# A change to a kernel

A Trainium2 kernel in Tile for eight cores. Each change is traced through the code before it is run; then its result is given, and at the end why.

## The inputs

From the reference program:

~~~python
D_MODEL = 1024
BATCH = 1
SEQ = 256
DEPTH = 2
HEAD_DIM = 64
RET_HEADS = 4
RET_DIM = RET_HEADS * HEAD_DIM
SSD_HEADS = 8
SSD_HEAD_DIM = 64
SSD_INNER = SSD_HEADS * SSD_HEAD_DIM
SSD_GROUPS = 2
SSD_STATE = 64
SSD_CONV = 4
SSD_CONV_DIM = SSD_INNER + 2 * SSD_GROUPS * SSD_STATE
SB_HEADS = 4
SB_DIM = SB_HEADS * HEAD_DIM
D_MIX = RET_DIM + SSD_INNER + SB_DIM
IN_SPLITS = (RET_DIM, RET_DIM, RET_DIM, RET_DIM, SSD_INNER, SSD_CONV_DIM, SSD_HEADS, SB_DIM, SB_DIM, SB_DIM)
D_IN = 4 * RET_DIM + SSD_INNER + SSD_CONV_DIM + SSD_HEADS + 3 * SB_DIM
CHUNK = 128
Q_BLOCK = 128
D_FF = 3584
N_EXPERTS = 8
TOP_K = 2
ROPE_BASE = 10000.0
EPS = 1e-6
N_DENSE = (DEPTH + 1) // 2
N_MOE = DEPTH // 2
kernel_name = 'hybrid_retention_ssd_stickbreaking_moe'
_drawn_inputs = setup_float32
def setup_float32(seed: int = 0) -> dict:
    key = jax.random.key(0)
    ks = jax.random.split(key, 20)
    f32 = jnp.float32
    nrm = lambda k, shape, fan: jax.random.normal(k, shape, f32) * (fan ** -0.5)
    gain = lambda k, shape: 1.0 + 0.02 * jax.random.normal(k, shape, f32)
    dt = jnp.exp(jax.random.uniform(ks[6], (DEPTH, SSD_HEADS), f32) * (math.log(0.1) - math.log(0.001)) + math.log(0.001))
    return {
        'x': jax.random.normal(ks[0], (BATCH, SEQ, D_MODEL), f32),
        'norm1_w': gain(ks[1], (DEPTH, D_MODEL)),
        'w_in': nrm(ks[2], (DEPTH, D_MODEL, D_IN), D_MODEL),
        'ret_norm_w': gain(ks[3], (DEPTH, RET_DIM)),
        'ssd_conv_w': nrm(ks[4], (DEPTH, SSD_CONV, SSD_CONV_DIM), SSD_CONV),
        'ssd_conv_b': 0.01 * jax.random.normal(ks[5], (DEPTH, SSD_CONV_DIM), f32),
        'ssd_dt_bias': dt + jnp.log(-jnp.expm1(-dt)),
        'ssd_a_log': jnp.log(jax.random.uniform(ks[7], (DEPTH, SSD_HEADS), f32, 1.0, 16.0)),
        'ssd_d': gain(ks[8], (DEPTH, SSD_HEADS)),
        'ssd_norm_w': gain(ks[9], (DEPTH, SSD_INNER)),
        'w_out': nrm(ks[10], (DEPTH, D_MIX, D_MODEL), D_MIX),
        'norm2_w': gain(ks[11], (DEPTH, D_MODEL)),
        'ffn_w_gate': nrm(ks[12], (N_DENSE, D_MODEL, D_FF), D_MODEL),
        'ffn_w_up': nrm(ks[13], (N_DENSE, D_MODEL, D_FF), D_MODEL),
        'ffn_w_down': nrm(ks[14], (N_DENSE, D_FF, D_MODEL), D_FF),
        'moe_router': nrm(ks[15], (N_MOE, D_MODEL, N_EXPERTS), D_MODEL),
        'moe_w_gate': nrm(ks[16], (N_MOE, N_EXPERTS, D_MODEL, D_FF), D_MODEL),
        'moe_w_up': nrm(ks[17], (N_MOE, N_EXPERTS, D_MODEL, D_FF), D_MODEL),
        'moe_w_down': nrm(ks[18], (N_MOE, N_EXPERTS, D_FF, D_MODEL), D_FF),
        'final_norm_w': gain(ks[19], (D_MODEL,)),
    }
def setup_float32(seed=0):
    import zlib
    import numpy as np
    out = dict(_drawn_inputs(seed))
    spreads = {}
    factors = {'ret_norm_w': 3.046, 'ssd_conv_b': 3.13, 'ssd_d': 3.156, 'final_norm_w': 2.837}
    for name, (base, spread) in spreads.items():
        noise = np.random.default_rng([zlib.crc32(name.encode()), seed]).standard_normal(out[name].shape)
        drawn = base * np.exp(spread * noise) if base else spread * noise
        out[name] = jnp.asarray(drawn.astype(out[name].dtype))
    for name, factor in factors.items():
        out[name] = (out[name] * factor).astype(out[name].dtype)
    return out
def setup_inputs():
    return {k: jnp.asarray(v).astype(jnp.bfloat16) for k, v in setup_float32(0).items()}
~~~

## The kernel

This version passes the check below. Parts that the changes do not touch are left out, as marked.

~~~python
import ml_dtypes
import numpy as np
import concourse.bass as bass
from concourse import mybir
AF = mybir.ActivationFunctionType
OP = mybir.AluOpType
AX = mybir.AxisListType
BF = mybir.dt.bfloat16
F32 = mybir.dt.float32
I32 = mybir.dt.int32
EIGHT = ("core_a", "core_b", "hbm")
EPS = 1e-6
NEG = -1e30
CAP = 128
NBUF = 14
EXPLN = "natural_log_exp_and_others"
SILU = "silu_and_others"
def input_shard_spec():
    return {
        "norm2_w": (None, EIGHT),
        "ret_norm_w": (None, ("core_a", "core_b")),
        "ssd_dt_bias": (None, EIGHT),
# ... lines 23 to 44 left out
    ident = np.eye(128, dtype=np.float32)
# ... lines 46 to 67 left out
def kernel(tc, ins, outs):
# ... lines 69 to 71 left out
    NB = bt_np.shape[2]
# ... lines 73 to 77 left out
    blk = pid % 2
    grp = pid // 4
    with tc.sbuf_pool(name="cst", bufs=1) as cst, tc.sbuf_pool(name="wbig", bufs=1) as wb, \
            tc.sbuf_pool(name="wk", bufs=1) as wk, tc.psum_pool(name="ps", bufs=1) as pp:
        TAGS = {"A": 4, "B": 2, "C": 1, "W": 1}
        cyc = [0]
        def ps(cols=512, dt=F32, tag=None):
            if tag is None:
                tag = "AAAABBC"[cyc[0] % 7]
                cyc[0] += 1
            return pp.tile([128, cols], dt, name="ps" + tag, tag=tag, bufs=TAGS[tag])
        def wt(shape, dt, name, tag=None, bufs=1):
            return wk.tile(shape, dt, name=name, tag=tag or name, bufs=bufs)
        def cs(shape, dt, name, tag=None):
            return cst.tile(shape, dt, name=name, tag=tag or name, bufs=1)
        def PRE(name):
            tc.keep_in_program_order(nc.scalar.preload_act_table_set(name))
# ... lines 95 to 100 left out
        bt = cs([128, NB], BF, "bt")
        nc.scalar.dma_start(out=bt[:], in_=bt_d[bass.ds(pid, 1)].rearrange("o p f -> p (o f)"))
        PRE(EXPLN)
        w_in = ins["w_in"]
        WD = [[], []]
        def load_win(l):
            src = w_in[l].rearrange("(k p) e -> p k e", p=128)
            wa = wb.tile([128, 2, 8, 256], BF, name=f"wa_{l}", tag="wbuf", bufs=NBUF)
            wc = wb.tile([128, 4096], BF, name=f"wc_{l}", tag="wbuf", bufs=NBUF)
# ... lines 110 to 114 left out
            def ld(dst, src_):
                rec(e.dma_start(out=dst, in_=src_))
            ld(wv[:, :, 128:129], src[:, :, bass.ds(2304 + pid, 1)])
            ld(wv[:, :, 0:64], src[:, :, bass.ds(512 + 64 * hq, 64)])
            ld(wv[:, :, 64:128], src[:, :, bass.ds(2824 + 64 * hq, 64)])
            ld(w1[:, :, 192:256], src[:, :, bass.ds(1536 + 64 * pid, 64)])
            ld(w1[:, :, 128:192], src[:, :, bass.ds(2176 + 64 * grp, 64)])
            ld(w1[:, :, 0:64], src[:, :, bass.ds(2048 + 64 * grp, 64)])
            ld(w1[:, :, 64:128], src[:, :, bass.ds(1024 + 64 * pid, 64)])
            ld(wqk[:, :, 128:192], src[:, :, bass.ds(256 + 64 * hq, 64)])
            ld(wqk[:, :, 0:64], src[:, :, bass.ds(64 * hq, 64)])
            ld(w7[:, :, 64:128], src[:, :, bass.ds(2312 + 64 * hq, 64)])
            ld(w7[:, :, 128:192], src[:, :, bass.ds(2568 + 64 * hq, 64)])
            ld(w7[:, :, 0:64], src[:, :, bass.ds(768 + 64 * hq, 64)])
            for a in (0, 128):
                nc.gpsimd.tensor_copy(wqk[:, :, a + 64:a + 96], wqk[:, :, a + 32:a + 64])
# ... lines 131 to 134 left out
        cvw, cvb = ins["ssd_conv_w"], ins["ssd_conv_b"]
        for (c0, r0, off) in ((64, 23, 64 * pid), (0, 23, 640 + 64 * grp), (0, 13, 512 + 64 * grp)):
            nc.gpsimd.dma_start(out=st_[r0:r0 + 8, c0:c0 + 64], in_=cvw[:, :, bass.ds(off, 64)].rearrange("l k c -> (l k) c"))
            nc.gpsimd.dma_start(out=st_[r0 + 8:r0 + 10, c0:c0 + 64], in_=cvb[:, bass.ds(off, 64)])
        sc_b = cs([128, 3, 2], BF, "sc_b")
        for k, nm in enumerate(("ssd_dt_bias", "ssd_a_log", "ssd_d")):
            nc.gpsimd.dma_start(out=sc_b[:, k, :], in_=ins[nm][:, :].rearrange("l o -> (l o)").partition_broadcast(128))
        W = [load_win(0)]
        ftb = cs([128, 512], F32, "ftb")
        nc.scalar.dma_start(out=ftb[:], in_=ft_d[bass.ds(pid, 1)].rearrange("o p f -> p (o f)"))
        dec, trig = ftb[:, 0:256], ftb[:, 256:512]
        identb = idb[:]
# ... lines 147 to 150 left out
        nc.vector.tensor_copy(f4[:], bt[:, 0:512])
        ident, kkm, triu, negtri = f4[:, 0:128], f4[:, 128:256], f4[:, 256:384], f4[:, 384:512]
        iota = cs([128, 128], F32, "iota")
        nc.gpsimd.tensor_copy(iota[:], iotab)
# ... lines 155 to 170 left out
        def load_wout(l):
            wo = cs([128, 8, 128], BF, f"wo_{l}")
            s = ins["w_out"][l]
            nc.sync.dma_start(out=wo[64:128, :, :], in_=s[256:768, :].rearrange("(r p) d -> p r d", p=64))
            nc.sync.dma_start(out=wo[0:64, 0:4, :], in_=s[0:256, :].rearrange("(r p) d -> p r d", p=64))
            nc.sync.dma_start(out=wo[0:64, 4:8, :], in_=s[768:1024, :].rearrange("(r p) d -> p r d", p=64))
            return wo
        def load_gu(tag, src, cols):
            t = wb.tile([128, 8, 512], BF, name=tag, tag="wbuf", bufs=NBUF)
            s = src.rearrange("(k p) f -> p k f", p=128)
            for hf in range(2):
                PF.append(nc.sync.dma_start(out=t[:, 4 * hf:4 * hf + 4, 0:cols], in_=s[:, 4 * hf:4 * hf + 4, 0:cols]))
            return t
        def load_dn(src, rows):
            t = wb.tile([128, 4, 1024], BF, name="wd", tag="wbuf", bufs=NBUF)
            nf = rows // 128
            for hf in range(2):
                a, b = 2 * hf, min(2 * hf + 2, nf)
                if b > a:
                    PF.append(nc.sync.dma_start(out=t[:, a:b, :], in_=src[a * 128:b * 128, :].rearrange("(f p) d -> p f d", p=128)))
            if rows % 128:
                PF.append(nc.sync.dma_start(out=t[0:rows % 128, nf, :], in_=src[nf * 128:rows, :]))
            return t
# ... lines 194 to 196 left out
        nc.sync.dma_start(out=stl[1:3, :], in_=ins["norm2_w"][:, :])
        nc.sync.dma_start(out=stl[0:1, :], in_=ins["norm1_w"][1:2, bass.ds(128 * pid, 128)])
        WO = [load_wout(0)]
        PF = []
        FG = load_gu("wg", ins["ffn_w_gate"][0], 448)
        nc.sync.dma_start(out=FG[:, :, 448:512], in_=ins["ffn_w_up"][0].rearrange("(k p) f -> p k f", p=128)[:, :, 384:448])
        FU = load_gu("wu", ins["ffn_w_up"][0], 384)
        FD0 = len(PF)
        FD = load_dn(ins["ffn_w_down"][0], 448)
        FD1 = len(PF)
        WO.append(load_wout(1))
        MG, MU, MD = [], [], []
# ... lines 209 to 221 left out
        SYNC = mybir.DependencyInfo(mybir.DependencyClass.Sync, mybir.DependencyReason.DATA)
        nxt = [FD1]
        def gate(dmas, ins_):
            for d in dmas:
                tc.add_manual_dep(d.ins, ins_.ins.name, SYNC, reason="load window")
        def window(n, ins_):
            gate(PF[nxt[0]:nxt[0] + n], ins_)
            nxt[0] += n
        pw = ps(tag="W")
        wmt = cs([128, 512], BF, "wmt")
        nc.vector.memset(wmt[:], 0.0)
        def warm(n):
            for _ in range(n):
                i = nc.tensor.matmul(pw[:, 0:512], lhsT=identb, rhs=wmt[:], start=True, stop=True)
                tc.keep_in_program_order(i)
        def pow_rstd(out, in_):
            nc.scalar.activation(out, in_, AF.Ln, bias=epsb[0:out.shape[0], :])
            nc.scalar.activation(out, out, AF.Exp, scale=-0.5)
        def bcast(rstd, n, tag, ptag=None):
            p = ps(tag=ptag)
            for i in range(n):
                nc.tensor.matmul(p[:, i * 128:(i + 1) * 128], lhsT=rstd[:, i:i + 1].to_broadcast([128, 128]),
                                 rhs=ident, start=True, stop=True)
            sb = wt([128, n * 128], F32, tag)
            nc.scalar.copy(sb[:], p[:, 0:n * 128])
            return sb
        def sigm(e, x):
            nc.scalar.activation(e, x, AF.Exp, scale=-1.0)
            nc.scalar.activation(e, e, AF.Ln, bias=1.0)
            nc.scalar.activation(e, e, AF.Exp, scale=-1.0)
# ... lines 252 to 257 left out
        xn_ = [0]
        def exchange(out_t, in_t, a2a=False):
            kw = {"rearrange": "R p S f -> S p R f"} if a2a else {"repeat": "R p f -> S p R f"}
            xn_[0] += 1
            with tc.collective(replica_groups=G8, shared_outs=[out_t], sems=1, stream=f"x{xn_[0]}") as cc:
                (r,) = cc.sems
                inc = cc.remote_dma_broadcast_einops(out_t, in_t, remote_sem=r, **kw)
                cc.wait_inc(r, inc, acquire=[out_t])
        def stats(gat, c0, n):
            v = gat[:, :, c0:c0 + 4].bitcast(F32)
            ss = wt([128, 2], F32, f"ss{n}")
            nc.vector.tensor_reduce(out=ss[:], in_=v.rearrange("p r b -> p b r"), op=OP.add, axis=AX.X)
            rs = wt([128, 2], F32, f"rs{n}")
            pow_rstd(rs[:], ss[:])
            return rs
        def ssq_pay(sq, scale_col, lo, hi, dst, ptag=None):
            p = ps(tag=ptag)
            for b in range(2):
                nc.tensor.matmul(p[:, b:b + 1], lhsT=sq[lo:hi, b * 128:(b + 1) * 128], rhs=scale_col[lo:hi, :], start=True, stop=True)
            return nc.vector.tensor_copy(dst, p[:, 0:2])
        warm(6)
        rs0 = wt([128, 2], F32, "rs0")
        ms0 = wt([128, 2], F32, "ms0")
        junk = wt([128, 1024], BF, "junk", "J2")
        for b in range(2):
            nc.scalar.activation(junk[:], xtok[:, b, :], AF.Square, scale=1.0 / 32, accum_out=ms0[:, b:b + 1])
        pow_rstd(rs0[:], ms0[:])
        pn1 = ps(1024, BF)
        nc.tensor.transpose(pn1[:, 0:8], stn[:, :], identb[0:8, 0:8])
        n1f = cs([128, 8], F32, "n1f")
        nc.vector.tensor_copy(n1f[:], pn1[:, 0:8])
        xT0 = wt([128, 8, 260], BF, "xT0", "E2")
        for k in range(8):
            p = ps(1024, BF)
# ... lines 292 to 294 left out
        pprm = ps(1024, BF)
        nc.tensor.transpose(pprm[:, 0:64], st_[:, :], identb[0:64, 0:64])
        prm = cs([128, 64], F32, "prm")
        nc.vector.tensor_copy(prm[:], pprm[:, 0:64])
        prl = cs([128, 5], F32, "prl")
        n1o, n2o, hw = prl[:, 0:1], prl[:, 1:3], prl[:, 3:5]
        sc = cs([128, 3, 2], F32, "sc")
        nc.vector.tensor_copy(sc[:], sc_b[:])
        aneg = cs([128, 2], F32, "aneg")
        nc.scalar.activation(aneg[:], sc[:, 1, :], AF.Exp)
        nc.vector.tensor_scalar(out=aneg[:], in0=aneg[:], scalar1=-1.0, scalar2=None, op0=OP.mult)
        dg1, dg2, dgd = [], [], []
        def diags(l, e):
            d2 = cs([128, 4, 128], BF, f"dg2_{l}")
            d1 = cs([64, 4, 64], BF, f"dg1_{l}")
            dd = cs([128, 64], BF, f"dgd_{l}")
            for k in range(4):
                e.tensor_scalar(out=d2[:, k, :], in0=identb, scalar1=prm[:, 23 + 4 * l + k:24 + 4 * l + k], scalar2=None, op0=OP.mult)
            for k in range(4):
                e.tensor_scalar(out=d1[:, k, :], in0=identb[0:64, 0:64], scalar1=prm[0:64, 13 + 4 * l + k:14 + 4 * l + k], scalar2=None, op0=OP.mult)
            e.tensor_scalar(out=dd[64:128, :], in0=identb[64:128, 64:128], scalar1=sc[64:128, 2, l:l + 1], scalar2=None, op0=OP.mult)
            dg1.append(d1)
            dg2.append(d2)
            dgd.append(dd)
        diags(0, nc.vector)
        ncb1 = cs([128, 2, 2], F32, "ncb1")
        nc.vector.tensor_scalar(out=ncb1[:, 0, :], in0=prm[:, 21:23], scalar1=-1.0, scalar2=None, op0=OP.mult)
        nc.vector.tensor_scalar(out=ncb1[:, 1, :], in0=prm[:, 31:33], scalar1=-1.0, scalar2=None, op0=OP.mult)
        xres = wt([128, 256], F32, "xres")
        p = ps(1024, BF)
        for b in range(2):
            nc.tensor.transpose(p[:, b * 128:(b + 1) * 128], xtok[:, b, bass.ds(128 * pid, 128)], identb)
        nc.scalar.copy(xres[:], p[:, 0:256])
        def mixer(l, xT, rs, xres):
            w1, wqk, wv, w7 = W[l]
            V, A, T, G = nc.vector, nc.scalar, nc.tensor, nc.gpsimd
            mm = dict(skip_group_check=True)
            def proj(wt_, c0, m=128, lo=0, tag=None):
                p = ps(tag=tag)
                for k in range(8):
                    T.matmul(p[lo:lo + m, 0:256], lhsT=wt_[:, k, c0:c0 + m], rhs=xT[:, k, 0:256], start=(k == 0), stop=(k == 7))
                return p
            def proj_own(wt_, c0, tag=None):
                p = ps(tag=tag)
                for k in range(8):
                    T.matmul(p[:, 0:128], lhsT=wt_[:, k, c0:c0 + 128], rhs=xT[:, k, bass.ds(128 * blk, 128)], start=(k == 0), stop=(k == 7))
                return p
            s2, s1 = S2[l], S1[l]
            zr = wt([128, 256], F32, "zr")
            dtr = wt([128, 2], F32, "dtr")
            dtm = wt([128, 2], F32, "dtm")
            dt_ = wt([128, 2], F32, "dt_")
            a_ = wt([128, 2], F32, "a_")
            vm = wt([128, 2], F32, "vm")
            vc = wt([128, 2, 64], F32, "vc")
            bv = wt([128, 2, 64], BF, "bv")
            ah = wt([128, 2, 2], BF, "ah")
            nacs = wt([128, 3], F32, "nacs")
            lt = wt([128, 384], F32, "lt")
            trb = wt([128, 256], F32, "trb")
            kb = wt([128, 256], F32, "kb")
            qa = wt([128, 128], F32, "qa")
            kk = wt([128, 256], F32, "kk")
            st = wt([128, 256], F32, "st")
            e2 = wt([128, 256], F32, "e2")
            e1 = wt([64, 256], F32, "e1")
            ez = wt([128, 256], F32, "ez")
            cx = wt([128, 256], BF, "cx")
            bs = wt([64, 256], BF, "bs")
            xdt = wt([128, 2, 64], BF, "xdt")
            mt = wt([128, 384], BF, "mt")
            gy = wt([128, 256], F32, "gy")
            sqs = wt([128, 256], BF, "sqs")
            qb = wt([128, 128], BF, "qb")
            kbb = wt([128, 256], BF, "kbb")
            gr = wt([64, 128], F32, "gr")
            gw = wt([64, 128], F32, "gw")
            zm = wt([128, 256], F32, "zm")
            zc = wt([128, 256], F32, "zc")
            sp = wt([128, 256], F32, "sp")
            ww = wt([128, 256], BF, "ww")
            sqr = wt([64, 128], F32, "sqr")
            rr = wt([64, 128], F32, "rr")
            pay32 = wt([128, 130], F32, "pay")
            pay = pay32[:].bitcast(BF)
            b2, b1 = prm[:, 31 + l:32 + l], prm[0:64, 21 + l:22 + l]
            with tc.manual_schedule(engines={mybir.EngineType.PE, mybir.EngineType.DVE, mybir.EngineType.Activation}):
                pv = ps(tag="A")
                for b in range(2):
                    for k in range(8):
                        T.matmul(pv[:, b * 129:(b + 1) * 129], lhsT=xT[:, k, b * 128:(b + 1) * 128], rhs=wv[:, k, :], start=(k == 0), stop=(k == 7))
                pvv = pv[:, 0:258].rearrange("p (b c) -> p b c", b=2)
                V.tensor_tensor(out=dtr[:], in0=pvv[:, :, 128], in1=rs[:], op=OP.mult)
                V.tensor_scalar(out=dtr[:], in0=dtr[:], scalar1=sc[:, 0, l:l + 1], scalar2=None, op0=OP.add)
                V.scalar_tensor_tensor(out=dtm[:], in0=dtr[:], scalar=-1.0, in1=dtr[:], op0=OP.mult, op1=OP.min)
                A.activation(dtm[:], dtm[:], AF.Exp)
                A.activation(dtm[:], dtm[:], AF.Ln, bias=1.0)
                V.tensor_reduce(out=vm[:], in_=pvv[:, :, 0:64], op=OP.add, axis=AX.X)
                V.tensor_scalar(out=vm[:], in0=vm[:], scalar1=1.0 / 64, scalar2=None, op0=OP.mult)
                g2 = proj(w1, 128, tag="A")
                V.scalar_tensor_tensor(out=dt_[:], in0=dtr[:], scalar=0.0, in1=dtm[:], op0=OP.max, op1=OP.add)
                V.tensor_scalar(out=a_[:], in0=dt_[:], scalar1=aneg[:, l:l + 1], scalar2=None, op0=OP.mult)
                V.tensor_copy(ah[:, 0, :], a_[:])
# ... lines 398 to 404 left out
                pa = ps(tag="B")
                T.matmul(pa[:, 0:128], lhsT=identb, rhs=lnegb, start=True, stop=False, **mm)
                T.matmul(pa[:, 256:384], lhsT=identb, rhs=lnegb, start=False, stop=False, **mm)
                for q in range(2):
                    T.matmul(pa[:, 0:128], lhsT=ah[:, q, 0:1].to_broadcast([128, 128]), rhs=triub, start=False, stop=(q == 1), **mm)
                    T.matmul(pa[:, 128:384], lhsT=ah[:, q, 1:2].to_broadcast([128, 128]), rhs=triu2b, start=False, stop=(q == 1), **mm)
                    T.matmul(pa[:, 384:386], lhsT=triub, rhs=ah[:, q, :], start=False, stop=(q == 1), **mm)
                    T.matmul(pa[:, 386:387], lhsT=lowb, rhs=ah[:, q, 0:1], start=False, stop=(q == 1), **mm)
                V.tensor_tensor(out=s1[:, 3:259], in0=g1[0:64, 0:256], in1=rb[0:64, :], op=OP.mult)
                V.tensor_tensor(out=zr[64:128, :], in0=g1[64:128, 0:256], in1=rb[64:128, :], op=OP.mult)
# ... lines 415 to 432 left out
                A.activation(lt[:, 256:384], pa[:, 256:384], AF.Exp, bias=nacs[:, 1:2])
                V.scalar_tensor_tensor(out=qb[64:128, :], in0=g7[64:128, 0:128], scalar=0.125, in1=rb[64:128, bass.ds(128 * blk, 128)], op0=OP.mult, op1=OP.mult)
                V.tensor_tensor(out=gr[:], in0=g7[0:64, 0:128], in1=rb[0:64, bass.ds(128 * blk, 128)], op=OP.mult)
                g8 = proj(w7, 128, 64, 64, tag="A")
                V.tensor_tensor(out=kbb[64:128, :], in0=g8[64:128, 0:256], in1=rb[64:128, :], op=OP.mult)
                g5 = proj(wqk, 128, tag="A")
                V.scalar_tensor_tensor(out=cx[:], in0=pc2[:, 0:256], scalar=b2, in1=e2[:], op0=OP.add, op1=OP.mult)
                V.scalar_tensor_tensor(out=bs[:], in0=pc2[0:64, 256:512], scalar=b1, in1=e1[:], op0=OP.add, op1=OP.mult)
                pz = ps(tag="C")
                for b in range(2):
                    c_ = slice(b * 128, (b + 1) * 128)
                    T.matmul(pz[:, c_], lhsT=identb, rhs=sbm[:, c_], start=(b == 0), stop=False, **mm)
                    T.matmul(pz[:, c_], lhsT=kbb[64:128, c_], rhs=qb[64:128, :], start=False, stop=True, **mm)
                A.copy(zc[:], pz[:, 0:256])
                V.tensor_tensor(out=kb[:], in0=g5[:, 0:256], in1=trb[:], op=OP.mult)
                g3 = proj_own(wqk, 0, tag="A")
# ... lines 449 to 457 left out
                pk = ps(tag="A")
                T.matmul(pk[:, 0:256], lhsT=kkm, rhs=kb[:], start=True, stop=True)
                V.tensor_tensor(out=qa[:], in0=g3[:, 0:128], in1=trb[:, bass.ds(128 * blk, 128)], op=OP.mult)
                A.activation(zm[:], zm[:], AF.Exp)
                A.activation(ez[64:128, :], ez[64:128, :], AF.Ln, bias=1.0)
                A.copy(kk[:], pk[:, 0:256])
                A.activation(zm[:], zm[:], AF.Ln, bias=1.0)
                A.activation(gw[:], gw[:], AF.Ln, bias=1.0)
# ... lines 466 to 468 left out
                for b in range(2):
                    V.tensor_scalar(out=xdt[:, b, :], in0=px[:, b * 64:(b + 1) * 64], scalar1=dt_[:, b:b + 1], scalar2=None, op0=OP.mult)
                V.tensor_tensor(out=mt[:], in0=pcb[:, 0:384], in1=lt[:], op=OP.mult)
                pst = ps(tag="A")
                for b in range(2):
                    T.matmul(pst[:, b * 128:(b + 1) * 128], lhsT=kk[:, b * 128:(b + 1) * 128], rhs=qa[:], start=True, stop=True)
                V.scalar_tensor_tensor(out=sp[:], in0=zc[:], scalar=0.0, in1=zm[:], op0=OP.max, op1=OP.add)
                py = ps(tag="A")
                T.matmul(py[64:128, 0:256], lhsT=dgd[l][64:128, :], rhs=cx[64:128, :], start=True, stop=False, **mm)
                T.matmul(py[64:128, 0:256], lhsT=xdt[:, 0, :], rhs=mt[:, 0:256], start=False, stop=False, **mm)
                T.matmul(py[64:128, 128:256], lhsT=xdt[:, 1, :], rhs=mt[:, 256:384], start=False, stop=True, **mm)
                V.tensor_tensor(out=st[:], in0=pst[:, 0:256], in1=dec, op=OP.mult)
                if l == 0:
                    ppl = ps(1024, BF, tag="B")
                    nc.tensor.transpose(ppl[:, 0:5], stl[0:5, :], identb[0:5, 0:5])
                    nc.vector.tensor_copy(prl[:], ppl[:, 0:5])
                V.scalar_tensor_tensor(out=gr[:], in0=gr[:], scalar=hw[0:64, l:l + 1], in1=gw[:], op0=OP.mult, op1=OP.mult)
                T.matmul(pz[:, 0:128], lhsT=negtri, rhs=sp[:, 0:128], start=False, stop=True, **mm)
                T.matmul(pz[:, 0:128], lhsT=nones[:], rhs=sp[:, 128:256], start=False, stop=True, **mm)
                T.matmul(pz[:, 128:256], lhsT=negtri, rhs=sp[:, 128:256], start=False, stop=True, **mm)
                A.activation(ww[:], pz[:, 0:256], AF.Exp)
                V.tensor_tensor(out=gy[64:128, :], in0=py[64:128, 0:256], in1=ez[64:128, :], op=OP.mult)
                pr = ps(tag="A")
                for b in range(2):
                    T.matmul(pr[0:64, 0:128], lhsT=vc[:, b, :], rhs=st[:, b * 128:(b + 1) * 128], start=(b == 0), stop=(b == 1))
                A.activation(sqr[:], pr[0:64, 0:128], AF.Square)
                A.activation(sqs[64:128, :], gy[64:128, :], AF.Square)
                po = ps(tag="B")
                for b in range(2):
                    T.matmul(po[0:64, 0:128], lhsT=bv[:, b, :], rhs=ww[:, b * 128:(b + 1) * 128], start=(b == 0), stop=(b == 1))
                pvr = ps(tag="A")
                T.matmul(pvr[0:64, 0:128], lhsT=j64[:], rhs=sqr[:], start=True, stop=True)
                V.tensor_tensor(out=gr[:], in0=pr[0:64, 0:128], in1=gr[:], op=OP.mult)
                pow_rstd(rr[:], pvr[0:64, 0:128])
                V.tensor_scalar(out=pay[64:128, 0:256], in0=gy[64:128, :], scalar1=hw[64:128, l:l + 1], scalar2=None, op0=OP.mult)
                V.tensor_copy(pay[0:64, 128:256], po[0:64, 0:128])
                ssq_pay(sqs, s256, 64, 128, pay[:, 256:260].bitcast(F32), "B")
                rin = V.tensor_tensor(out=pay[0:64, 0:128], in0=gr[:], in1=rr[:], op=OP.mult)
            warm(7)
            window(*((4, rin) if l == 0 else (4, rin)))
            mg32 = wt([128, 8, 130], F32, f"mg{l}", "E1" if l else "E0")
            exchange(mg32[:], pay32[:])
            mg = mg32[:].bitcast(BF)
            sv = mg[:, :, 256:260].bitcast(F32)
            gs = wt([128, 4], F32, "gs")
            for g in range(2):
                nc.vector.tensor_reduce(out=gs[:, 2 * g:2 * g + 2], in_=sv[:, 4 * g:4 * g + 4, :].rearrange("p r b -> p b r"), op=OP.add, axis=AX.X)
            pow_rstd(gs[:], gs[:])
            wo = WO[l]
            p0, p1, pp2 = ps(), ps(), ps()
            for r in range(4):
                nc.tensor.matmul(p0[:, 0:256], lhsT=wo[64:128, r, :], rhs=mg[64:128, r, 0:256], start=(r == 0), stop=(r == 3))
            for r in range(4):
                nc.tensor.matmul(p1[:, 0:256], lhsT=wo[64:128, 4 + r, :], rhs=mg[64:128, 4 + r, 0:256], start=(r == 0), stop=(r == 3))
            gb = ps()
            for i in range(4):
                nc.tensor.matmul(gb[:, i * 128:(i + 1) * 128], lhsT=gs[:, i:i + 1].to_broadcast([128, 128]), rhs=ident, start=True, stop=True)
            for h in range(4):
                nc.tensor.matmul(pp2[:, 0:256], lhsT=wo[0:64, h, :], rhs=mg[0:64, 2 * h:2 * h + 2, 0:128], start=(h == 0), stop=False)
            for h in range(4):
                nc.tensor.matmul(pp2[:, 0:256], lhsT=wo[0:64, 4 + h, :], rhs=mg[0:64, 2 * h:2 * h + 2, 128:256], start=False, stop=(h == 3))
            warm(4)
            t0 = wt([128, 256], F32, "t0")
            t1 = wt([128, 256], F32, "t1")
            xn = wt([128, 256], F32, f"xmix{l}")
            nc.scalar.copy(t0[:], p0[:, 0:256])
            nc.scalar.copy(t1[:], p1[:, 0:256])
            nc.vector.tensor_tensor(out=t0[:], in0=t0[:], in1=gb[:, 0:256], op=OP.mult)
            nc.vector.tensor_tensor(out=t1[:], in0=t1[:], in1=gb[:, 256:512], op=OP.mult)
            nc.vector.tensor_tensor(out=t0[:], in0=t0[:], in1=t1[:], op=OP.add)
            nc.vector.tensor_tensor(out=t0[:], in0=t0[:], in1=xres[:], op=OP.add)
            nc.vector.tensor_tensor(out=xn[:], in0=pp2[:, 0:256], in1=t0[:], op=OP.add)
            return xn
        def send_x(x, wcol, n):
            pay32 = wt([128, 130], F32, f"payx{n}")
            pay = pay32[:].bitcast(BF)
            sq = wt([128, 256], BF, "sqx")
            nc.scalar.activation(sq[:], x[:], AF.Square)
            nc.vector.tensor_scalar(out=pay[:, 0:256], in0=x[:], scalar1=wcol, scalar2=None, op0=OP.mult)
            rin = ssq_pay(sq, s1024, 0, 128, pay[:, 256:260].bitcast(F32))
            if n == 1:
                gate(WD[1], rin)
                window(2, rin)
            else:
                window(10, rin)
            warm(9 if n == 1 else 6)
            g32 = wt([128, 8, 130], F32, f"gx{n}", "E0" if n == 2 else "E1")
            exchange(g32[:], pay32[:])
            return g32[:].bitcast(BF)
        x1 = mixer(0, xT0, rs0, xres)
        h1 = send_x(x1, n2o[:, 0:1], 1)
        diags(1, nc.gpsimd)
        nc.gpsimd.tensor_scalar(out=rtr[:], in0=rt_b[:], scalar1=n2o[:, 1:2], scalar2=None, op0=OP.mult)
        rs1 = stats(h1, 256, 1)
        PRE(SILU)
        rb1 = bcast(rs1, 2, "rb")
        pd = [ps(tag="A") for _ in range(4)]
        act = wt([128, 4, 256], BF, "act0", "J2")
        for j in range(4):
            m = 128 if j < 3 else 64
            pgu = ps(tag="BBC"[j % 3])
            for k in range(8):
                nc.tensor.matmul(pgu[:, 0:256], lhsT=FG[:, k, j * 128:(j + 1) * 128], rhs=h1[:, k, 0:256], start=(k == 0), stop=(k == 7))
            if j < 3:
                for k in range(8):
                    nc.tensor.matmul(pgu[:, 256:512], lhsT=FU[:, k, j * 128:(j + 1) * 128], rhs=h1[:, k, 0:256], start=(k == 0), stop=(k == 7))
            fa = wt([128, 256], F32, "fa", bufs=2)
            nc.vector.tensor_tensor(out=fa[0:m], in0=pgu[0:m, 0:256], in1=rb1[0:m], op=OP.mult)
            nc.scalar.activation(fa[0:m], fa[0:m], AF.Silu)
            up = pgu[:, 256:512] if j < 3 else pgu[64:128, 0:256]
            nc.vector.tensor_tensor(out=act[0:m, j, :], in0=up, in1=fa[0:m], op=OP.mult)
            for d in range(8):
                nc.tensor.matmul(pd[d // 2][:, (d % 2) * 256:(d % 2) * 256 + 256], lhsT=FD[0:m, j, d * 128:(d + 1) * 128], rhs=act[0:m, j, :],
                                 start=(j == 0 and d % 2 == 0), stop=(j == 3), skip_group_check=True)
        fpay = wt([128, 8, 256], BF, "fpay", "P1")
        for q in range(4):
            dst = fpay[:, 2 * q:2 * q + 2, :]
# ... lines 586 to 588 left out
            else:
                nc.scalar.copy(dst, src)
        window(2, rin)
        warm(8)
        frec = wt([128, 8, 256], BF, "frec", "E2")
        exchange(frec[:], fpay[:], a2a=True)
        PRE(EXPLN)
# ... lines 596 to 599 left out
        nc.vector.tensor_tensor(out=x2[:], in0=pf[:, 0:256], in1=rb1[:], op=OP.mult)
        nc.vector.tensor_tensor(out=x2[:], in0=x2[:], in1=x1[:], op=OP.add)
        h2 = send_x(x2, n1o, 2)
        rs2 = stats(h2, 256, 2)
# ... lines 604 to 609 left out
        for b in range(2):
            nc.tensor.transpose(pt[:, b * 128:(b + 1) * 128], x3[:, b * 128:(b + 1) * 128], ident)
        pl = ps()
        for b in range(2):
# ... lines 614 to 616 left out
        nc.vector.tensor_tensor(out=mpay[:, 0:256].rearrange("p (b d) -> p b d", b=2), in0=pt[:, 0:256].rearrange("p (b d) -> p b d", b=2),
                                in1=n2row[:].rearrange("p (o d) -> p o d", o=1).to_broadcast([128, 2, 128]), op=OP.mult)
        rin = nc.scalar.copy(mpay[:, 256:292].bitcast(F32), pl[:, 0:18])
        window(len(PF), rin)
        x3t = wt([128, 256], F32, "x3t")
        nc.scalar.copy(x3t[:], pt[:, 0:256])
        yT = [ps(tag="A"), ps(tag="A")]
        pg = [ps(tag="A"), ps(tag="A")]
        pu = [ps(tag="B"), ps(tag="B")]
        for t in pg + pu + yT:
            tc.keep_in_program_order(nc.tensor.matmul(t[:], lhsT=identb, rhs=wmt[:], start=True, stop=True))
        mgx32 = wt([128, 8, 146], F32, "mgx", "E2")
        exchange(mgx32[:], mpay32[:])
        mgx = mgx32[:].bitcast(BF)
        st18 = wt([128, 18], F32, "st18")
        nc.vector.tensor_reduce(out=st18[:], in_=mgx[:, :, 256:292].bitcast(F32).rearrange("p r c -> p c r"), op=OP.add, axis=AX.X)
        lgr = st18[:, 2:18].rearrange("p (b e) -> p b e", b=2)
        top = wt([128, 2, 8], F32, "top")
        for b in range(2):
            nc.vector.max(out=top[:, b, :], in_=lgr[:, b, :])
        mskb = wt([128, 2, 8], BF, "mskb")
        nc.vector.tensor_tensor(out=mskb[:], in0=lgr, in1=top[:, :, 1:2].to_broadcast([128, 2, 8]), op=OP.is_ge)
        ppos = ps(tag="C")
        nc.tensor.matmul(ppos[:, 0:8], lhsT=striub, rhs=mskb[:, 0, :], start=True, stop=True)
        nc.tensor.matmul(ppos[:, 8:16], lhsT=striub, rhs=mskb[:, 1, :], start=True, stop=False)
        nc.tensor.matmul(ppos[:, 8:16], lhsT=onesb[:], rhs=mskb[:, 0, :], start=False, stop=True)
        nc.tensor.matmul(ppos[:, 16:24], lhsT=onesb[:], rhs=mskb[:, 0, :], start=True, stop=False)
        nc.tensor.matmul(ppos[:, 16:24], lhsT=onesb[:], rhs=mskb[:, 1, :], start=False, stop=True)
        pos = wt([128, 2, 8], F32, "pos")
        nc.vector.scalar_tensor_tensor(out=pos[:], in0=ppos[:, 0:16].rearrange("p (b e) -> p b e", b=2), scalar=1.0, in1=mskb[:], op0=OP.add, op1=OP.mult)
        nc.vector.tensor_scalar(out=pos[:], in0=pos[:], scalar1=-1.0, scalar2=None, op0=OP.add)
        poso = wt([128, 2], F32, "poso")
        nc.vector.tensor_copy(poso[:], pos[:, :, bass.ds(pid, 1)].rearrange("p b o -> p (b o)"))
        oh = wt([128, 2, CAP], BF, "oh")
        for b in range(2):
            nc.vector.tensor_scalar(out=oh[:, b, :], in0=iota[:], scalar1=poso[:, b:b + 1], scalar2=None, op0=OP.is_equal)
        cnt = wt([128, 1], I32, "cnt")
        nc.vector.tensor_scalar(out=cnt[:], in0=ppos[:, bass.ds(16 + pid, 1)], scalar1=float(CAP), scalar2=32.0, op0=OP.min, op1=OP.max)
        cmx = wt([128, 1], I32, "cmx")
        nc.vector.tensor_reduce(out=cmx[:], in_=ppos[:, 16:24], op=OP.max, axis=AX.X)
        posb = wt([128, 2, 8], BF, "posb")
        nc.gpsimd.tensor_copy(posb[:], pos[:])
        rs3 = wt([128, 2], F32, "rs3")
        pow_rstd(rs3[:], st18[:, 0:2])
        hn = wt([128, 2, 8, 128], BF, "hn", "P1")
        nc.scalar.mul(hn[:, 0], mgx[:, :, 0:128], rs3[:, 0:1])
        nc.vector.tensor_scalar(out=hn[:, 1], in0=mgx[:, :, 128:256], scalar1=rs3[:, 1:2], scalar2=None, op0=OP.mult)
        hg = wt([128, 8, CAP], BF, "hg")
        for q in range(2):
# ... lines 666 to 672 left out
            if q:
                nc.scalar.copy(dst, src)
            else:
                nc.vector.tensor_copy(dst, src)
# ... lines 677 to 679 left out
        nc.gpsimd.tensor_tensor(out=g2_[:], in0=top[:, :, 1], in1=top[:, :, 0], op=OP.subtract)
        nc.vector.tensor_copy(le[:], lgr[:, :, bass.ds(pid, 1)].rearrange("p b o -> p (b o)"))
        nc.vector.tensor_tensor(out=le[:], in0=le[:], in1=top[:, :, 0], op=OP.subtract)
        nc.gpsimd.tensor_tensor(out=le[:], in0=le[:], in1=rs3[:], op=OP.mult)
        nc.gpsimd.tensor_tensor(out=g2_[:], in0=g2_[:], in1=rs3[:], op=OP.mult)
        nc.scalar.activation(ge[:], le[:], AF.Exp)
        nc.scalar.activation(g2_[:], g2_[:], AF.Exp)
        nc.vector.tensor_scalar(out=g2_[:], in0=g2_[:], scalar1=1.0, scalar2=None, op0=OP.add)
        nc.vector.reciprocal(g2_[:], g2_[:])
        nc.vector.tensor_tensor(out=ge[:], in0=ge[:], in1=g2_[:], op=OP.mult)
# ... lines 690 to 698 left out
        nc.vector.tensor_copy(gslot[:], pgs[:, 0:1])
        nreg = nc.values_load(cnt[0:1, 0:1], engines=[mybir.EngineType.PE], min_val=32, max_val=CAP)
        sr = nc.tensor.shape_register(0)
        nc.tensor.move_shape([sr], [[(1, nreg)]])
        S = wt([128, 8, 256], BF, "S")
        def gate_up(c):
            for (pt_, wt_) in ((pg[c % 2], MG[c]), (pu[c % 2], MU[c])):
                for j in range(4):
                    for k in range(8):
                        nc.tensor.matmul(pt_[:, j * CAP:(j + 1) * CAP].shape_from_register(sr), lhsT=wt_[:, k, j * 128:(j + 1) * 128],
                                         rhs=hg[:, k, :].shape_from_register(sr), start=(k == 0), stop=(k == 7))
            ma = wt([128, 512], F32, "ma", bufs=2)
            am = wt([128, 4, CAP], BF, "am", bufs=3)
            nc.scalar.activation(ma[:], pg[c % 2][:], AF.Silu)
            nc.vector.tensor_tensor(out=am[:].rearrange("p j s -> p (j s)"), in0=pu[c % 2][:], in1=ma[:], op=OP.mult)
            return am
        def down(c, am):
            jd = [(j, d) for j in range(4) for d in range(8)] if c < 6 else [(j, d) for d in range(8) for j in range(4)]
            for j, d in jd:
                    nc.tensor.matmul(yT[d // 4][:, (d % 4) * CAP:(d % 4 + 1) * CAP].shape_from_register(sr), lhsT=MD[c][:, j, d * 128:(d + 1) * 128],
                                     rhs=am[:, j, :].shape_from_register(sr), start=(c == 0 and j == 0 and d % 4 == 0), stop=(c == 6 and j == 3), skip_group_check=True)
        def build_s(q):
            p = ps(tag="C")
            for e in range(2):
                for b in range(2):
                    nc.tensor.matmul(p[:, (2 * e + b) * 128:(2 * e + b + 1) * 128], lhsT=posb[:, b, 2 * q + e:2 * q + e + 1].to_broadcast([128, 128]),
                                     rhs=identb, start=True, stop=True)
            nc.vector.tensor_scalar(out=S[:, 2 * q:2 * q + 2, :].rearrange("p e t -> p (e t)"), in0=p[:], scalar1=pidx[:, 0:1], scalar2=None, op0=OP.is_equal)
        def second_pass():
            pos2 = wt([128, 2], F32, "pos2")
            nc.vector.tensor_scalar(out=pos2[:], in0=poso[:], scalar1=-float(CAP), scalar2=None, op0=OP.add)
            oh2 = wt([128, 2, CAP], BF, "oh")
            for b in range(2):
# ... lines 732 to 744 left out
            PRE(SILU)
            yac = wt([128, 8 * CAP], F32, "yac", "E2")
            nc.vector.memset(yac[:], 0.0)
            with tc.For_i(0, 3584, 512) as f0:
                wg = wb.tile([128, 8, 512], BF, name="wg", tag="wbuf", bufs=NBUF)
                wu = wb.tile([128, 8, 512], BF, name="wu", tag="wbuf", bufs=NBUF)
                wd = wb.tile([128, 4, 1024], BF, name="wd", tag="wbuf", bufs=NBUF)
                for t_, nm in ((wg, "moe_w_gate"), (wu, "moe_w_up")):
                    nc.sync.dma_start(out=t_[:], in_=ins[nm][0, 0].rearrange("(k p) f -> p k f", p=128)[:, :, bass.ds(f0, 512)])
                nc.sync.dma_start(out=wd[:], in_=ins["moe_w_down"][0, 0][bass.ds(f0, 512), :].rearrange("(f p) d -> p f d", p=128))
                pg2, pu2 = ps(tag="B"), ps(tag="B")
                for pt_, wt_ in ((pg2, wg), (pu2, wu)):
                    for j in range(4):
                        for k in range(8):
                            nc.tensor.matmul(pt_[:, j * CAP:(j + 1) * CAP], lhsT=wt_[:, k, j * 128:(j + 1) * 128], rhs=hg2[:, k, :],
                                             start=(k == 0), stop=(k == 7))
                ma = wt([128, 512], F32, "ma", bufs=2)
# ... lines 762 to 764 left out
                y2 = [ps(tag="A"), ps(tag="A")]
# ... lines 766 to 769 left out
                for hf in range(2):
                    v = yac[:, hf * 512:(hf + 1) * 512]
                    nc.vector.tensor_tensor(out=v, in0=v, in1=y2[hf][:], op=OP.add)
            yTs2 = wt([128, 8, CAP], BF, "yTs", "J2")
            ypay2 = wt([128, 8, 128], BF, "ypay", "gb")
            for hf in range(2):
                nc.vector.tensor_copy(yTs2[:, 4 * hf:4 * hf + 4, :], yac[:, hf * 512:(hf + 1) * 512].rearrange("p (d s) -> p d s", d=4))
# ... lines 777 to 782 left out
            pid2 = wt([128, 1], F32, "pid2")
            nc.vector.tensor_scalar(out=pid2[:], in0=pidx[:], scalar1=float(CAP), scalar2=None, op0=OP.add)
            for q in range(4):
                p = ps(tag="C")
                for e in range(2):
                    for b in range(2):
                        nc.tensor.matmul(p[:, (2 * e + b) * 128:(2 * e + b + 1) * 128], lhsT=posb[:, b, 2 * q + e:2 * q + e + 1].to_broadcast([128, 128]),
                                         rhs=identb, start=True, stop=True)
                nc.vector.tensor_scalar(out=S2_[:, 2 * q:2 * q + 2, :].rearrange("p e t -> p (e t)"), in0=p[:], scalar1=pid2[:, 0:1], scalar2=None, op0=OP.is_equal)
# ... lines 792 to 794 left out
            for b in range(2):
                for e in range(8):
                    nc.tensor.matmul(p[:, b * 128:(b + 1) * 128], lhsT=S2_[:, e, b * 128:(b + 1) * 128], rhs=yrec2[:, e, :], start=(e == 0), stop=(e == 7))
            xm = nc.scalar.copy(x3t[:], p[:, 0:256])
            gate([nc.scalar.preload_act_table_set(EXPLN)], xm)
            nc.vector.tensor_tensor(out=x4[:], in0=x4[:], in1=x3t[:], op=OP.add)
# ... lines 801 to 839 left out
        def send_y():
            for b in range(2):
                nc.scalar.activation(junk2[:], x4[:, b * 128:(b + 1) * 128], AF.Square, scale=1.0 / 32, accum_out=ms4[:, b:b + 1])
                nc.vector.tensor_tensor(out=epay[:, b * 128:(b + 1) * 128], in0=x4[:, b * 128:(b + 1) * 128], in1=fnw[:], op=OP.mult)
            nc.vector.tensor_copy(epay[:, 256:260].bitcast(F32), ms4[:])
            exchange(eg32[:], epay32[:])
# ... lines 846 to 859 left out
~~~

## The check

Each version is built for the chip and then run in the instruction-level simulator with its race detector on. The run must end, and the outputs must be finite and agree with the reference within bounds. A version can fail by a data race, a semaphore race, a deadlock, NaN or inf, wrong values, a read of memory that it has not written, or a refusal by the build. The simulator fills memory that was never written with NaN and refuses most reads of bytes that still belong to an earlier tile. Tile gives a tile its slot at its first write; tiles of one tag take their slots in the order in which the code first writes them, while other ready work may be reordered; a deadlock over slots is found when the kernel is built. The race detector takes semaphore waits and drains, with what follows from them, as order. Queue order serves between TensorE's matmuls and transposes, except in the row-tile case below; on another engine it does not order a compute instruction's write after an earlier compute instruction's read, whatever the distance. It also counts as data races, when nothing orders them, two engines on one PSUM bank and 32-partition quadrant, reads included; two matmuls from different row tiles of one tiling mode into one bank and quadrant; and two Pool instructions in which different Q7 cores both read or both write the same 16 partitions, the cores being counted from each operand's start partition. A wait on an engine's compute instruction covers its earlier compute instructions. Most reads of SBUF or PSUM bytes last written under another tensor's name are refused, padding included.

## Change 1, to the kernel above

~~~diff
--- before.py
+++ after.py
@@ -337,8 +337,10 @@
             def proj_own(wt_, c0, tag=None):
                 p = ps(tag=tag)
                 for k in range(8):
-                    T.matmul(p[:, 0:128], lhsT=wt_[:, k, c0:c0 + 128], rhs=xT[:, k, bass.ds(128 * blk, 128)], start=(k == 0), stop=(k == 7))
+                    T.matmul(p[:, 0:128], lhsT=wt_[:, k, c0:c0 + 128], rhs=xo[:, k, :], start=(k == 0), stop=(k == 7))
                 return p
+            xo = wt([128, 8, 128], BF, "xo", "J2")
+            G.tensor_copy(xo[:], xT[:, :, bass.ds(128 * blk, 128)])
             s2, s1 = S2[l], S1[l]
             zr = wt([128, 256], F32, "zr")
             dtr = wt([128, 2], F32, "dtr")
@@ -511,33 +513,30 @@
             mg = mg32[:].bitcast(BF)
             sv = mg[:, :, 256:260].bitcast(F32)
             gs = wt([128, 4], F32, "gs")
-            for g in range(2):
-                nc.vector.tensor_reduce(out=gs[:, 2 * g:2 * g + 2], in_=sv[:, 4 * g:4 * g + 4, :].rearrange("p r b -> p b r"), op=OP.add, axis=AX.X)
-            pow_rstd(gs[:], gs[:])
             wo = WO[l]
-            p0, p1, pp2 = ps(), ps(), ps()
-            for r in range(4):
-                nc.tensor.matmul(p0[:, 0:256], lhsT=wo[64:128, r, :], rhs=mg[64:128, r, 0:256], start=(r == 0), stop=(r == 3))
-            for r in range(4):
-                nc.tensor.matmul(p1[:, 0:256], lhsT=wo[64:128, 4 + r, :], rhs=mg[64:128, 4 + r, 0:256], start=(r == 0), stop=(r == 3))
-            gb = ps()
-            for i in range(4):
-                nc.tensor.matmul(gb[:, i * 128:(i + 1) * 128], lhsT=gs[:, i:i + 1].to_broadcast([128, 128]), rhs=ident, start=True, stop=True)
-            for h in range(4):
-                nc.tensor.matmul(pp2[:, 0:256], lhsT=wo[0:64, h, :], rhs=mg[0:64, 2 * h:2 * h + 2, 0:128], start=(h == 0), stop=False)
-            for h in range(4):
-                nc.tensor.matmul(pp2[:, 0:256], lhsT=wo[0:64, 4 + h, :], rhs=mg[0:64, 2 * h:2 * h + 2, 128:256], start=False, stop=(h == 3))
-            warm(4)
             t0 = wt([128, 256], F32, "t0")
             t1 = wt([128, 256], F32, "t1")
             xn = wt([128, 256], F32, f"xmix{l}")
-            nc.scalar.copy(t0[:], p0[:, 0:256])
-            nc.scalar.copy(t1[:], p1[:, 0:256])
-            nc.vector.tensor_tensor(out=t0[:], in0=t0[:], in1=gb[:, 0:256], op=OP.mult)
-            nc.vector.tensor_tensor(out=t1[:], in0=t1[:], in1=gb[:, 256:512], op=OP.mult)
-            nc.vector.tensor_tensor(out=t0[:], in0=t0[:], in1=t1[:], op=OP.add)
-            nc.vector.tensor_tensor(out=t0[:], in0=t0[:], in1=xres[:], op=OP.add)
-            nc.vector.tensor_tensor(out=xn[:], in0=pp2[:, 0:256], in1=t0[:], op=OP.add)
+            with tc.manual_schedule(engines={mybir.EngineType.PE, mybir.EngineType.DVE, mybir.EngineType.Activation}):
+                pp2, p0, p1, gb = ps(tag="A"), ps(tag="A"), ps(tag="A"), ps(tag="A")
+                T.matmul(pp2[:, 0:256], lhsT=ident, rhs=xres[:], start=True, stop=False)
+                for g in range(2):
+                    V.tensor_reduce(out=gs[:, 2 * g:2 * g + 2], in_=sv[:, 4 * g:4 * g + 4, :].rearrange("p r b -> p b r"), op=OP.add, axis=AX.X)
+                pow_rstd(gs[:], gs[:])
+                for r in range(4):
+                    T.matmul(p0[:, 0:256], lhsT=wo[64:128, r, :], rhs=mg[64:128, r, 0:256], start=(r == 0), stop=(r == 3))
+                    T.matmul(pp2[:, 0:256], lhsT=wo[0:64, r, :], rhs=mg[0:64, 2 * r:2 * r + 2, 0:128], start=False, stop=False)
+                for r in range(4):
+                    T.matmul(p1[:, 0:256], lhsT=wo[64:128, 4 + r, :], rhs=mg[64:128, 4 + r, 0:256], start=(r == 0), stop=(r == 3))
+                    T.matmul(pp2[:, 0:256], lhsT=wo[0:64, 4 + r, :], rhs=mg[0:64, 2 * r:2 * r + 2, 128:256], start=False, stop=(r == 3))
+                for i in range(4):
+                    T.matmul(gb[:, i * 128:(i + 1) * 128], lhsT=gs[:, i:i + 1].to_broadcast([128, 128]), rhs=ident, start=True, stop=True)
+                A.copy(t0[:], p0[:, 0:256])
+                A.copy(t1[:], p1[:, 0:256])
+                V.tensor_tensor(out=t0[:], in0=t0[:], in1=gb[:, 0:256], op=OP.mult)
+                V.tensor_tensor(out=t1[:], in0=t1[:], in1=gb[:, 256:512], op=OP.mult)
+                V.tensor_tensor(out=t0[:], in0=t0[:], in1=t1[:], op=OP.add)
+                V.tensor_tensor(out=xn[:], in0=pp2[:, 0:256], in1=t0[:], op=OP.add)
             return xn
         def send_x(x, wcol, n):
             pay32 = wt([128, 130], F32, f"payx{n}")
~~~

### Trace

1. Hunks in order.
 - `proj_own` takes `rhs=xo[:, k, :]` instead of a register-offset slice of `xT`.
 - New tile `xo`, [128, 8, 128] BF, tag "J2", bufs 1, filled by one Pool `tensor_copy` from `xT[:, :, bass.ds(128 * blk, 128)]`.
 - The tail of `mixer` moves into a second `manual_schedule` block. `p0`, `p1`, `pp2`, `gb` go from cycled `ps()` to tag "A".
 - `xres` enters `pp2` through an identity matmul, and the DVE add of `xres` goes.
 - The `pp2` matmuls interleave with `p0` and `p1`, and `warm(4)` goes.

2. Bounds and bytes of `xo`. `blk = pid % 2` is 0 or 1, so the columns read are 0..127 or 128..255. `xT0` is [128, 8, 260]. For layer 1 the printed names point to `h2`, a bf16 view of a [128, 8, 130] F32 tile, so also 260 columns; the call itself is in a left-out line. `proj` already reads columns 0:256 of every `k`, so these bytes have writers. The copy fills all 8 × 128 elements on 128 partitions, so each of `xo[:, 0, :]`, `xo[:, 3, :]`, `xo[:, 7, :]` is written under the name `xo` before a matmul reads it.

3. Is the copy legal on Pool? Source and destination are both SBUF bf16, both start at partition 0, and dim 0 steps one row. Each Q7 core works on its own 16 partitions of both operands, so no two cores meet on a partition. A register offset in the free dimension changes no partition. The Trainium skill warns that consecutive Pool instructions are not a barrier between cores; here each core reads the partitions it owns, and the consumers are on PE, ordered by Tile's wait.

4. Does tag "J2" jam or grow? Printed tiles: `junk` 1024 × 2 = 2048 bytes, `xo` 8 × 128 × 2 = 2048, `act0` 4 × 256 × 2 = 2048, `yTs` 2048. No growth.
 First writes in code order: `junk`, `xo` of layer 0, `act0`, `xo` of layer 1, later tiles. `junk` has only ACT writers, done before the mixer. The last reader of `xo` for layer 0 is a `proj_own` matmul; `act0` is written after `x1`, which depends on that mixer. `act0`'s last reader is the `FD` matmul at j = 3, whose result leads to `x2` and `h2`, the source of the next `xo`. The dependencies run forward only; no cycle.

5. Could Pool stall something the copy needs? For layer 1 the copy must follow the arrival of `gx2`. The exchange has `cc.wait_inc(r, inc, acquire=[out_t])`, and the copy reads that acquired tile, so Tile tracks the read. That exchange was issued earlier, so a Pool queue held at the copy holds back only later work. `diags(1, nc.gpsimd)` comes earlier in the code and does not need `xo`.

6. PSUM slots in the new block. "A" has 4 slots, and exactly four tiles are live: `pp2`, `p0`, `p1`, `gb`. First writes on PE: the identity matmul into `pp2`, then `p0` at r = 0, then `p1`, then `gb` at i = 0. This matches the order of the `ps(tag="A")` calls.
 The four "A" tiles before them are `pst`, `py`, `pr`, `pvr`. Their readers are `st`, `gy`, `sqr` with `gr`, and `pow_rstd(rr[:], pvr...)`, all in the first block and before the payload is complete. None waits on the second block, so every slot becomes free.

7. Can the three fixed orders cross? PE: identity, `p0`/`pp2` pairs, `p1`/`pp2` pairs, `gb`. DVE: two reductions, then the products. ACT: Ln, Exp on `gs`, copy `t0`, copy `t1`. PE reaches `gb` needing ACT's Exp, which needs DVE's reductions, which need only `mg`. ACT's copies need `p0` and `p1`, issued before `gb`. DVE's first product needs `t0` and `gb`. Every edge points forward. The identity matmul ahead of the gathered data needs only `ident` and `xres`, both earlier.

8. Accumulation in `pp2`. The identity matmul has `start=True, stop=False` over [128, 256], clearing the bits of its bank in all four quadrants and writing `xres`. Then r = 0 adds `wo[0:64, 0]` with `mg[0:64, 0:2, 0:128]`; r = 3 uses `mg[0:64, 6:8, ...]`; the second loop does `wo[0:64, 4]` to `wo[0:64, 7]` with columns 128:256, and stops at r = 3. The eight terms equal the old `h` loops. Do the other `start=True` matmuls damage this group? `p0`, `p1` and `gb` own other banks, and `first_mm` clears only its own bank. The sum is intact.
 `gb`'s four groups each start and stop on their own 128 columns without later accumulation, so clearing each other's bits costs nothing.

9. Dtypes. The identity matmul has `ident` F32 (a slice of `f4`) and `xres` F32, both 128 partitions; 256 output columns fit a bank. For layer 0 `xres` is the F32 tile filled by `nc.scalar.copy`. The later matmuls into `pp2` are bf16 on both operands. All add into fp32 PSUM, and an identity product carries the residual without meaningful loss.

10. Row tiles. `p0` takes rows 64:128, `pp2` rows 0:64, now alternating, so they may overlap in the array. Do two row tiles of one mode meet in one bank? `p0` and `p1` receive only rows 64:128; `pp2` receives 0:64 plus the 128-row identity, which is a different tiling mode. The check counts different row tiles of one mode, and here each bank holds one per mode. The skill's page on TensorE states that matmuls start and end in program order, which keeps the identity ahead of the adds.

11. Engines on one bank. ACT reads `p0` and `p1` after their last matmuls through Tile's waits; PE by then writes other banks. DVE reads `gb` and `pp2` after their last matmuls. Each DVE operation has at most one PSUM tensor: `gb` with `t0`, `pp2` with `t0`. No collision.

12. Removed waits and the cycle counter. Dropping the DVE add also drops its read of `xres`, replaced by PE's tracked read. `warm(4)` wrote only `pw`, which nothing printed reads.
 `cyc` no longer advances by 4 in each mixer, so after layer 0 it is behind by 4, after layer 1 by 8, which is 1 modulo 7. Might a cycled tile now ask for "A" while all four are held? `pd` holds them during the FFN, where `pgu` names "BBC" explicitly and `rb1` precedes. `yT` and `pg` hold them later, where the printed allocations `ppos` and `build_s` name "C"; `pt` and `pl` come before, and their readers do not need `yT`. Lines 666 to 672 and 690 to 698 are left out, so allocations there stay open.

13. Forecast. Nothing traced leads to a fault. The riskiest new access is the accumulation of the residual into `pp2` across fp32 and two row modes, closed by `start=True, stop=False` on a bank no other group shares. The second is `xo` on "J2", closed by its full write and the forward order of the slot's users. What remains open is the shifted tag cycle in unprinted allocations. The version should pass.

Verdict before the run: it passes the check (chance of passing: 87 in 100).

### Result

The version passed the check.

## Why change 1 passed

A near version deadlocked:

~~~text
concourse.bass_interp.DeadlockException: Deadlock detected!
Tile gx2_878 (needed by I-880, InstRemoteDMABroadcastHostgenTriggerAnt from kernel.py::262) is waiting for a slot of tag 'E0' of pool 'wk' (bufs=1); all of that tag's slots are held by mg0_624.
Tile mg1_1133 (needed by I-1135, InstRemoteDMABroadcastHostgenTriggerAnt from kernel.py::262) is waiting for a slot of tag 'E1' of pool 'wk' (bufs=1); all of that tag's slots are held by gx1_689.
Tile xo_377 (needed by I-378, InstTensorCopy from kernel.py::343) is waiting for a slot of tag 'E2' of pool 'wk' (bufs=1); all of that tag's slots are held by xT0_314.
[cut]
~~~

From that version to this one:

~~~diff
--- before.py
+++ after.py
@@ -340,5 +340,5 @@
                     T.matmul(p[:, 0:128], lhsT=wt_[:, k, c0:c0 + 128], rhs=xo[:, k, :], start=(k == 0), stop=(k == 7))
                 return p
-            xo = wt([128, 8, 128], BF, "xo", "E2")
+            xo = wt([128, 8, 128], BF, "xo", "J2")
             G.tensor_copy(xo[:], xT[:, :, bass.ds(128 * blk, 128)])
             s2, s1 = S2[l], S1[l]
~~~

The easiest place to break is the slot for `xo`. `G.tensor_copy(xo[:], xT[:, :, bass.ds(128 * blk, 128)])` needs a free slot for its first write while its source is still in use. The line that keeps this right is `xo = wt([128, 8, 128], BF, "xo", "J2")`. In layer 0 the previous printed holder of "J2" is `junk`, written only by the two `AF.Square` activations and never read in the printed code, so its slot frees without the copy.

The near version differs only in the tag, "E2". Its message says that `xo_377`, needed by the copy I-378, waits for the only "E2" slot (bufs=1), held by `xT0_314`. That copy reads `xT0`, and so do `proj` and the `pv` matmuls, so `xT0` cannot be released before the copy runs, and the copy cannot run before the release. The rule, from the message and the code, is that a one-slot tag cannot serve both the source and the destination of one copy.

The waits of `gx2_878` on "E0" and `mg1_1133` on "E1" are likely downstream: layer 0's mixer never finishes. A deadlock over slots is found when the kernel is built, so this version was never simulated.

For layer 1, the last printed holder of "J2" is `act0`, whose `FD` matmuls end before `x2` and `h2` exist.

On a chip. No chip run of this version is shown, and a pass in the simulator leaves that open.

The trace in hindsight. The forecast was right. Step 4 decided it: it lists the "J2" tiles in order of first write and finds that each earlier holder ends without needing the `xo` that follows it. Recounted: `xo` is 8 × 128 × 2 = 2048 bytes, equal to `junk` and `act0`; four "A" tiles are live against four slots; `cyc` loses 4 per mixer, 8 in all, 1 modulo 7. The pass settles, for the simulator, the doubt of step 12 over cycled tags in unprinted allocations, and the alternating row tiles of step 10. Steps 2 and 5 took `gx2` as layer 1's source with the call left out; step 2 also took the writers of `xT0` from left-out lines.

To carry over. When a change adds a tile on a shared one-slot tag, name the tile that holds the slot at the new tile's first write, and check that its last access does not depend on that write, above all that it is not the source of the same copy.
